# A change to a kernel

A Trainium2 kernel in raw Bass for eight cores. Each change is traced through the code before it is run; then its result is given, and at the end why.

## The inputs

From the reference program:

~~~python
D_MODEL = 1024
BATCH = 8
SEQ = 8192
DEPTH = 2
CHUNK = 128
GMLP_WIDTH = D_MODEL // 2
SGU_GROUPS = 4
SGU_GROUP_WIDTH = GMLP_WIDTH // SGU_GROUPS
DIFF_HEADS = 4
DIFF_HEAD_DIM = D_MODEL // 16
DIFF_QK_WIDTH = 2 * DIFF_HEADS * DIFF_HEAD_DIM
DIFF_V_WIDTH = DIFF_HEADS * 2 * DIFF_HEAD_DIM
ROPE_DIM = DIFF_HEAD_DIM // 4
ROPE_THETA = 500000.0
Q_BLOCK = 128
CONV_WIDTH = D_MODEL // 2
CONV_K = 3
N_BRANCHES = 3
BRANCH_WIDTH = 512
IN_WIDTH = 2 * GMLP_WIDTH + 2 * DIFF_QK_WIDTH + DIFF_V_WIDTH + 3 * CONV_WIDTH + N_BRANCHES * D_MODEL
D_FF = ((8 * D_MODEL // 3 + 255) // 256) * 256
ALPHA = (2 * DEPTH) ** 0.25
BETA = (8 * DEPTH) ** -0.25
EPS = 1e-5
MAX_POS_OFFSET = 4096
kernel_name = "hybrid_gmlp_diffattn_shortconv_deepnorm"
def setup_inputs(seed: int = 0) -> dict:
    key = jax.random.key(seed)
    ks = jax.random.split(key, 24)
    f32 = jnp.float32
    def nrm(k, shape, fan_in, scale=1.0):
        return jax.random.normal(k, shape, f32) * (scale * fan_in ** -0.5)
    def gain(k, shape):
        return 1.0 + 0.01 * jax.random.normal(k, shape, f32)
    def small(k, shape, s=0.01):
        return s * jax.random.normal(k, shape, f32)
    x = jax.random.normal(ks[0], (BATCH, SEQ, D_MODEL), f32)
    positions = (jax.random.randint(ks[1], (BATCH, 1), 0, MAX_POS_OFFSET, dtype=jnp.int32)
                 + jnp.arange(SEQ, dtype=jnp.int32)[None, :])
    return {
        "x": x,
        "positions": positions,
        "w_in": nrm(ks[2], (DEPTH, D_MODEL, IN_WIDTH), D_MODEL),
        "w_sgu": nrm(ks[3], (DEPTH, SGU_GROUPS, CHUNK, CHUNK), CHUNK),
        "b_sgu": gain(ks[4], (DEPTH, SGU_GROUPS, CHUNK)),
        "sgu_ln_g": gain(ks[5], (DEPTH, GMLP_WIDTH)),
        "sgu_ln_b": small(ks[6], (DEPTH, GMLP_WIDTH)),
        "lambda_q1": small(ks[7], (DEPTH, DIFF_HEAD_DIM), 0.1),
        "lambda_k1": small(ks[8], (DEPTH, DIFF_HEAD_DIM), 0.1),
        "lambda_q2": small(ks[9], (DEPTH, DIFF_HEAD_DIM), 0.1),
        "lambda_k2": small(ks[10], (DEPTH, DIFF_HEAD_DIM), 0.1),
        "subln_g": gain(ks[11], (DEPTH, 2 * DIFF_HEAD_DIM)),
        "conv_w": nrm(ks[12], (DEPTH, CONV_WIDTH, CONV_K), CONV_K),
        "w_branch": nrm(ks[13], (DEPTH, N_BRANCHES, BRANCH_WIDTH, D_MODEL), BRANCH_WIDTH),
        "w_o": nrm(ks[14], (DEPTH, D_MODEL, D_MODEL), D_MODEL, BETA),
        "ln1_g": gain(ks[15], (DEPTH, D_MODEL)),
        "ln1_b": small(ks[16], (DEPTH, D_MODEL)),
        "w_gate_up": nrm(ks[17], (DEPTH, D_MODEL, 2 * D_FF), D_MODEL),
        "w_down": nrm(ks[18], (DEPTH, D_FF, D_MODEL), D_FF, BETA),
        "ln2_g": gain(ks[19], (DEPTH, D_MODEL)),
        "ln2_b": small(ks[20], (DEPTH, D_MODEL)),
    }
~~~

## The kernel

This version passes the check below. Parts that the changes do not touch are left out, as marked.

~~~python
import contextlib
import math
import numpy as np
import concourse.bass as bass
import concourse.mybir as mybir
from concourse.bass_utils import run_bass_kernel_spmd
F32 = mybir.dt.float32
BF16 = mybir.dt.bfloat16
I32 = mybir.dt.int32
AF = mybir.ActivationFunctionType
ALU = mybir.AluOpType
AX = mybir.AxisListType
ENGS = ("pe", "act", "dve", "pool", "sp")
D = 1024
KC = 8
DEPTH = 2
TT = 512
DFF = 2816
NFF = 22
ALPHA = (2 * DEPTH) ** 0.25
EPS = 1e-5
ROPE_THETA = 500000.0
N_CORES = 8
BLK_LEN = [4096] * 8 + [4608] * 8 + [4096] * 2 + [4096] * 11 + [2816] * 8 + [2048]
NBLK = len(BLK_LEN)
BLK_OFF = [0]
for _x in BLK_LEN:
    BLK_OFF.append(BLK_OFF[-1] + _x)
WCOLS = BLK_OFF[-1]
SLOT = 4608
NSLOT = 3
NKV = 4
VW = 130
SM_L = 48
SM_LN1G, SM_LN1B, SM_LN2G, SM_LN2B, SM_SUBG, SM_CONV = 0, 8, 16, 24, 32, 33
SM_FS = 96
SM_TRI = 98
SM_ID = SM_TRI + 128
SM_WSG = SM_ID + 128
NSM = SM_WSG + DEPTH * 512
RW_L = 1920
RW_G, RW_B, RW_BS, RW_LAM, RW_SG = 0, 512, 1024, 1536, 1792
NRW = DEPTH * RW_L
MAGIC = 12582912.0
TWO_PI = 2.0 * math.pi
CW1 = 6.28125
CW2 = TWO_PI - CW1
PI_LO = 3.1415925
class Buf:
    __slots__ = ("name", "w", "r")
    def __init__(self, name=""):
        self.name = name
        self.w = {}
        self.r = {}
class Op:
    __slots__ = ("eng", "fn", "deps", "signals", "dma_key", "tok", "idx", "tag", "cost", "late", "table", "narrow")
class Prog:
    def __init__(self):
        self.ops = []
        self.dma_count = {}
        self.tag = ""
    def op(self, eng, fn, reads=(), writes=(), dma_key=None, cost=200, late=0, table="", narrow=False):
        o = Op()
        o.eng = eng
        o.fn = fn
        o.dma_key = dma_key
        o.signals = False
        o.tag = self.tag
        o.cost = cost
        o.late = late
        o.table = table
        o.narrow = narrow
        o.idx = len(self.ops)
        deps = set()
        for b in reads:
            deps.update(b.w.values())
        for b in writes:
            deps.update(b.w.values())
            deps.update(b.r.values())
        o.deps = deps
        key = ("dma", dma_key) if dma_key is not None else eng
        for b in reads:
            b.r[key] = o.idx
        for b in writes:
            b.w[key] = o.idx
        if dma_key is not None:
            n = self.dma_count.get(dma_key, 0) + 1
            self.dma_count[dma_key] = n
            o.tok = (("dma", dma_key), 16 * n)
        else:
            o.tok = None
        self.ops.append(o)
        if eng == "pe":
            self.last_pe = o.idx
        return o
    @staticmethod
    def _skip(p, o):
        return p.dma_key is None and o.dma_key is None and p.eng == "pe" and o.eng == "pe"
    def order(self):
        ops = self.ops
        n = len(ops)
        preds = [set(o.deps) for o in ops]
        last_pe = None
        last_key = {}
        runs = [[], []]
        kind = None
        for o in ops:
            if o.eng == "pe":
                if last_pe is not None:
                    preds[o.idx].add(last_pe)
                last_pe = o.idx
            if o.dma_key is not None:
                if o.dma_key in last_key:
                    preds[o.idx].add(last_key[o.dma_key])
                last_key[o.dma_key] = o.idx
            if o.table:
                k = o.table == "gelu"
                if k != kind:
                    runs = [runs[1], []]
                    kind = k
                preds[o.idx].update(runs[0])
                runs[1].append(o.idx)
        left = [len(p) for p in preds]
        succ = [[] for _ in ops]
        for i in range(n):
            for d in preds[i]:
                succ[d].append(i)
        ready = [0.0] * n
        free = {e: 0.0 for e in ENGS}
        soon = {e: [] for e in ENGS}
        later = {e: [] for e in ENGS}
        per = {e: [] for e in ENGS}
        table = ""
        wide = True
        wire = {e: 0.0 for e in ENGS}
        for o in ops:
            if left[o.idx] == 0:
                later[o.eng].append((0.0, o.idx))
        done = 0
        while done < n:
            best, be = None, None
            for e in ENGS:
                if soon[e]:
                    t = free[e]
                elif later[e]:
                    t = max(free[e], min(later[e])[0])
                else:
                    continue
                if best is None or t < best:
                    best, be = t, e
            keep = []
            for x in later[be]:
                if x[0] <= best:
                    soon[be].append(x[1])
                else:
                    keep.append(x)
            later[be] = keep
            i = min(soon[be])
            soon[be].remove(i)
            o = ops[i]
            per[be].append(o)
            c = o.cost
            if o.table and o.table != table:
                c += 1283
                table = o.table
            if be == "pe" and o.narrow == wide:
                c += 120
                wide = not o.narrow
            free[be] = best + c
            if o.dma_key is not None:
                wire[be] = max(wire[be], best + c) + o.late - 2000
                fin = wire[be] + 2000
            else:
                fin = best + c + o.late
            for j in succ[i]:
                p = ops[j]
                if i not in p.deps or (p.eng == be and o.dma_key is None):
                    r = best + c
                else:
                    r = fin + (150 if p.eng == "pe" else 95)
                if r > ready[j]:
                    ready[j] = r
                left[j] -= 1
                if left[j] == 0:
                    later[p.eng].append((ready[j], j))
            done += 1
        self.span = max(free.values())
        return per
    def resolve(self):
        ops = self.ops
        self.per = self.order()
        for o in ops:
            for d in o.deps:
                p = ops[d]
                if p.dma_key is None and not self._skip(p, o):
                    p.signals = True
        cnt = {e: 0 for e in ENGS}
        for e in ENGS:
            for o in self.per[e]:
                if o.dma_key is None and o.signals:
                    cnt[e] += 1
                    o.tok = (e, cnt[e])
        self.waits = [None] * len(ops)
        for e in ENGS:
            wd = {}
            for o in self.per[e]:
                need = {}
                for d in o.deps:
                    p = ops[d]
                    if self._skip(p, o) or p.tok is None:
                        continue
                    sk, v = p.tok
                    if v > need.get(sk, 0):
                        need[sk] = v
                ws = []
                for sk, v in need.items():
                    if v > wd.get(sk, 0):
                        wd[sk] = v
                        ws.append((sk, v))
                self.waits[o.idx] = ws
        return cnt
    def emit(self, nc, final_wait_tokens=()):
        self.resolve()
        sem_keys = list(ENGS) + [("dma", k) for k in self.dma_count]
        with contextlib.ExitStack() as st:
            sems = {}
            for k in sem_keys:
                nm = "s_" + (k if isinstance(k, str) else "d_" + str(k[1]))
                sems[k] = st.enter_context(nc.semaphore(nm))
            block = st.enter_context(nc.Block())
            per = self.per
            waits = self.waits
            def run(engine_name, eng):
                for o in per[engine_name]:
                    for s, v in waits[o.idx]:
                        eng.wait_ge(sems[s], v)
                    ins = o.fn(eng)
                    if o.dma_key is not None:
                        ins.then_inc(sems[("dma", o.dma_key)], 16)
                    elif o.signals:
                        ins.then_inc(sems[o.eng], 1)
                if engine_name == "sp":
                    for (s, v) in final_wait_tokens:
                        eng.wait_ge(sems[s], v)
            @block.tensor
            def _(e):
                run("pe", e)
            @block.scalar
            def _(e):
                run("act", e)
            @block.vector
            def _(e):
                run("dve", e)
            @block.gpsimd
            def _(e):
                run("pool", e)
            @block.sync
            def _(e):
                run("sp", e)
def build_program(S, lambda_inits):
    NT = S // TT
    NS = DEPTH * NT
    nc = bass.Bass("TRN2", target_bir_lowering=False)
    P = Prog()
    xT_d = nc.dram_tensor("xT", [D, S], F32, kind="ExternalInput").ap()
    pos_d = nc.dram_tensor("pos", [1, S], I32, kind="ExternalInput").ap()
    wst_d = nc.dram_tensor("wst", [DEPTH, 128, WCOLS], F32, kind="ExternalInput").ap()
    sm_d = nc.dram_tensor("sm", [128, NSM], F32, kind="ExternalInput").ap()
    rw_d = nc.dram_tensor("rw", [1, NRW], F32, kind="ExternalInput").ap()
    outT_d = nc.dram_tensor("outT", [D, S], F32, kind="ExternalOutput").ap()
    wbf_d = nc.dram_tensor("wbf", [DEPTH, 128, WCOLS], BF16, kind="Internal").ap()
    cs_d = nc.dram_tensor("cs", [128, 2, S], F32, kind="Internal").ap()
    kt_d = nc.dram_tensor("ktc", [DEPTH, 4, 128, S], BF16, kind="Internal").ap()
    qt_d = nc.dram_tensor("qtc", [2, 4, 128, TT], BF16, kind="Internal").ap()
    vv_d = nc.dram_tensor("vvc", [DEPTH, NT, 128, 4, 4 * VW], BF16, kind="Internal").ap()
    x1_d = nc.dram_tensor("x1f", [D, S], F32, kind="Internal").ap()
    x1b_d = nc.dram_tensor("x1b", [D, S], BF16, kind="Internal").ap()
# ... lines 278 to 282 left out
    with st:
        def sb(name, shape, dt):
            return st.enter_context(nc.sbuf_tensor(name, shape, dt))
        wring = sb("wring", [128, NSLOT, SLOT], BF16)
# ... lines 287 to 308 left out
        at = sb("at", [128, 2, 2, 128], F32)
# ... lines 310 to 313 left out
        NPG = 58
# ... lines 315 to 353 left out
        pp = [st.enter_context(nc.psum_tensor("pp%d" % i, [128, 1024], F32)) for i in range(4)]
# ... lines 355 to 364 left out
        pt_b = [Buf("pt%d" % i) for i in range(4)]
        at_b = [[Buf("at%d%d" % (i, k)) for k in range(2)] for i in range(2)]
        atq_b = [Buf("atq0"), Buf("atq1")]
        yn_b = [Buf("yn0"), Buf("yn1")]
# ... lines 369 to 385 left out
        def size(ap):
            k = 1
            for x in ap.shape[1:]:
                k *= x
            return k
        def whole(ap):
            k = 1
            for x in ap.shape:
                k *= x
            return k
        def dma(eng, out, in_, key, reads=(), writes=()):
            return P.op(eng, lambda e: e.dma_start(out=out, in_=in_), reads=reads, writes=writes, dma_key=key, cost=900 if eng == "pool" else 70, late=2000 + whole(out) * (4 if eng == "pool" and "w" in key else 2) // 330)
        def act(out, in_, func, reads, writes, scale=1.0, bias=None, accum=None):
            kw = {"scale": scale}
            if bias is not None:
                kw["bias"] = bias
            if accum is not None:
                kw["accum_out"] = accum
            tab = "gelu" if func == AF.Gelu else "ln" if func == AF.Ln else "exp" if func in (AF.Exp, AF.Tanh) else ""
            P.op("act", lambda e: e.activation(out=out, in_=in_, func=func, **kw), reads=reads, writes=writes,
                 cost=180 + 0.82 * size(out) + (190 if func == AF.Identity or accum is not None else 0), table=tab)
        def tt(eng, out, a, b, op, reads, writes):
            c = size(out)
            P.op(eng, lambda e: e.tensor_tensor(out=out, in0=a, in1=b, op=op), reads=reads, writes=writes,
                 cost=(600 if c < 8 else 100 + 2.3 * c) if eng == "pool" else 150 + 1.15 * c)
        def stt(out, a, scalar, b, op0, op1, reads, writes):
            P.op("dve", lambda e: e.scalar_tensor_tensor(out=out, in0=a, scalar=scalar, in1=b, op0=op0, op1=op1), reads=reads, writes=writes, cost=200 + size(out))
        def ts(out, a, s1, s2, op0, op1, reads, writes):
            c = 150 + 0.75 * size(out)
            if op1 is None:
                P.op("dve", lambda e: e.tensor_scalar(out=out, in0=a, scalar1=s1, scalar2=None, op0=op0), reads=reads, writes=writes, cost=c)
            else:
                P.op("dve", lambda e: e.tensor_scalar(out=out, in0=a, scalar1=s1, scalar2=s2, op0=op0, op1=op1), reads=reads, writes=writes, cost=c)
        def copy(eng, out, in_, reads, writes):
            P.op(eng, lambda e: e.tensor_copy(out=out, in_=in_), reads=reads, writes=writes, cost=150 + 0.6 * size(out))
        def recip(out, in_, reads, writes):
            P.op("dve", lambda e: e.reciprocal(out=out, in_=in_), reads=reads, writes=writes, cost=170)
        def fill(out, v, writes):
            P.op("dve", lambda e: e.memset(out, v), writes=writes, cost=200 + 0.5 * size(out))
        def mm(out, lhsT, rhs, start, stop, reads, bank, loose=False, narrow=False):
            c = (56 if narrow else 0.42 * size(out) + 2)
            if loose:
                P.op("pe", lambda e: e.matmul(out, lhsT=lhsT, rhs=rhs, start=start, stop=stop, skip_group_check=True), reads=reads, writes=[bank], cost=c, late=180)
            else:
                P.op("pe", lambda e: e.matmul(out, lhsT=lhsT, rhs=rhs, start=start, stop=stop), reads=reads, writes=[bank], cost=c, late=180, narrow=narrow)
        gp_state = {"i": 0}
        def gp_bank():
            i = gp_state["i"] % 2
            gp_state["i"] += 1
            return gb[i], gb_b[i]
        dma("sp", smt[:], sm_d[:, 0:SM_TRI], "c_sm", writes=[const_b])
        fill(cst[:], 0.0, [const_b])
        fill(cst[:, 0:1], 4.0 * EPS, [const_b])
        fill(cst[:, 8:10], -0.5, [const_b])
        fill(onesb[:], 1.0, [const_b])
        fill(carry[:], 0.0, [carry_b])
        fill(brow[:], 0.0, [const_b])
        fill(vst[:], 1.0, vst_b)
        RC = 1024
        tmpr = arena[:, 0:16, :].bitcast(F32).rearrange("p a c -> p (a c)")
        posi = arena[:, 16:20, :].bitcast(I32).rearrange("p a c -> p (a c)")
        rope_b = pg[0:20]
        def rope_chunk(r0):
            n = min(RC, S - r0)
            ang = tmpr[:, 0:n]
            kk = tmpr[:, RC:RC + n]
            yy = tmpr[:, 2 * RC:2 * RC + n]
            zz = tmpr[:, 3 * RC:3 * RC + n]
            tls = [csd_b[t] for t in range(r0 // TT, (r0 + n) // TT)]
            dma("sp", posi[:, 0:n], pos_d[:, r0:r0 + n].partition_broadcast(128), "c_p", writes=rope_b)
            copy("dve", ang, posi[:, 0:n], rope_b, rope_b)
            ts(ang, ang, smt[:, SM_FS:SM_FS + 1], None, ALU.mult, None, rope_b + [const_b], rope_b)
            ts(kk, ang, 1.0 / TWO_PI, MAGIC, ALU.mult, ALU.add, rope_b, rope_b)
            ts(kk, kk, -MAGIC, None, ALU.add, None, rope_b, rope_b)
            stt(yy, kk, -CW1, ang, ALU.mult, ALU.add, rope_b, rope_b)
            stt(yy, kk, -CW2, yy, ALU.mult, ALU.add, rope_b, rope_b)
            ts(zz, yy, PI_LO, -PI_LO, ALU.min, ALU.max, rope_b, rope_b)
            act(zz, zz, AF.Sin, rope_b, rope_b)
            dma("sp", cs_d[:, 1, r0:r0 + n], zz, "c_cs", reads=rope_b, writes=tls)
            ts(yy, yy, math.pi / 2, None, ALU.add, None, rope_b, rope_b)
            ts(kk, yy, math.pi, None, ALU.is_gt, None, rope_b, rope_b)
            stt(yy, kk, -TWO_PI, yy, ALU.mult, ALU.add, rope_b, rope_b)
            ts(ang, yy, PI_LO, -PI_LO, ALU.min, ALU.max, rope_b + tls, rope_b)
            act(ang, ang, AF.Sin, rope_b, rope_b)
            dma("sp", cs_d[:, 0, r0:r0 + n], ang, "c_cs", reads=rope_b, writes=tls)
        def setup():
# ... lines 472 to 483 left out
            for l in range(DEPTH):
# ... lines 485 to 505 left out
                act(lv[:, 386:388], lv[:, 384:386], AF.Exp, lb_, lb_)
                stt(cst[:, 1 + l:2 + l], lv[:, 387:388], -li, lv[:, 386:387], ALU.add, ALU.subtract, lb_, [const_b])
                ts(gsf[:, l, :], gsf[:, l, :], 1.0 - li, None, ALU.mult, None, [const_b], [const_b])
        def lt(s):
            return s // NT, s % NT
        def blocks_of(s):
            d = s - 1 if 0 <= s - 1 < NS else None
            i = s + 1 if 0 <= s + 1 < NS else None
            out = []
            if d is not None:
                out += [(lt(d)[0], b) for b in range(8, 18)]
            if i is not None:
                out += [(lt(i)[0], b) for b in (37, 2, 3, 0, 1, 4)]
            if d is not None:
                out += [(lt(d)[0], b) for b in range(18, 37)]
            if i is not None:
                out += [(lt(i)[0], b) for b in (5, 6, 7)]
            return out
# ... lines 524 to 528 left out
        for l_, b_ in wseq:
            if l_ == 0 and b_ not in cast_order:
                cast_order.append(b_)
        def cast_first(n):
            for b_ in cast_order[0:n]:
                src = slice(BLK_OFF[b_], BLK_OFF[b_ + 1])
                dma("pool", wbf_d[0, :, src], wst_d[0, :, src], "wc%d" % b_, writes=[wbf_b[0][b_]])
            del cast_order[0:n]
        def wblock(l, b):
            n = wst_["n"]
            wst_["n"] += 1
            assert wseq[n] == (l, b)
            while wst_["emitted"] <= min(n + NSLOT - 1, len(wseq) - 1):
                k = wst_["emitted"]
                l_, b_ = wseq[k]
                s_ = k % NSLOT
                src, slot = slice(BLK_OFF[b_], BLK_OFF[b_ + 1]), wring[:, s_, 0:BLK_LEN[b_]]
                dma("sp", slot, wbf_d[l_, :, src], "w%d" % s_, reads=[wbf_b[l_][b_]], writes=[wslot_b[s_]])
                wst_["emitted"] += 1
            return wring[:, n % NSLOT, :], wslot_b[n % NSLOT]
        def w8(l, b):
            wv, wb = wblock(l, b)
            return wv[:, 0:4096].rearrange("p (kc c) -> p kc c", kc=KC), wb
        bgq = []
        for l in range(1, DEPTH):
            for b in range(NBLK):
                for o0 in range(0, BLK_LEN[b], 1024):
                    bgq.append((l, b, BLK_OFF[b] + o0, min(1024, BLK_LEN[b] - o0)))
        bgn = {"i": 0}
        def background(upto):
            while bgn["i"] < min(upto, len(bgq)):
                l, b, c0, n = bgq[bgn["i"]]
                r = bgn["i"] % 4
                o = dma("pool", wbf_d[l, :, c0:c0 + n], wst_d[l, :, c0:c0 + n], "bg%d" % r, writes=[wbf_b[l][b], bgk_b[r]])
                o.deps.add(P.last_pe)
                bgn["i"] += 1
        bgk_b = [Buf("bgk%d" % i) for i in range(4)]
        steps = []
        for s in range(NS):
            l, t = lt(s)
            for c in range(4):
                for h in range(2):
                    for kb in range(t + 1):
                        diag = kb == t
                        steps.append((s, c, h, kb, 2 if diag and h == 0 else 4, kb == 0, diag))
        per_slot = [sum(1 for x in steps if x[0] == s) for s in range(NS)]
        qready = set()
        kvready = set()
        kvn = {"i": 0}
        tails = []
        def kvload(upto):
            while kvn["i"] <= min(upto, len(steps) - 1):
                i = kvn["i"]
                kvn["i"] += 1
                s, c, h, kb, nk, first, diag = steps[i]
                l = lt(s)[0]
                assert (l, kb) in kvready
                r = i % NKV
                dma("sp", kring[:, r, :], kt_d[l, c, :, kb * TT:(kb + 1) * TT], "kk%d" % r, reads=[ktd_b[l][kb]], writes=[kslot_b[r]])
                dma("sp", vring[:, r, :], vv_d[l, kb, :, c, :], "kv%d" % r, reads=[vvd_b[l][kb]], writes=[vslot_b[r]])
        def qk(i):
            s, c, h, kb, nk, first, diag = steps[i]
            assert s in qready
            r = i % NKV
            for half in range(nk // 2):
                for k2 in range(2):
                    kt = 2 * half + k2
                    for hh in range(2):
                        mm(pp[half][:, hh * 512 + k2 * 256:hh * 512 + k2 * 256 + 256],
                           kring[hh * 64:(hh + 1) * 64, r, kt * 128:(kt + 1) * 128],
                           q2[hh * 64:(hh + 1) * 64, s % 2, c, h * 256:(h + 1) * 256],
                           True, True, [kslot_b[r], q_b[s % 2]], sh_b[half], narrow=True)
            for half in range(nk // 2):
                p_ = (2 * i + half) % 4
                act(pt[:, p_, :], pp[half][:], AF.Exp, [sh_b[half]], [pt_b[p_]], scale=0.125)
                if diag and half == nk // 2 - 1:
                    v = pt[:, p_, :].rearrange("p (h a c) -> p h a c", h=2, a=4)[:, :, 0:4:3, :]
                    tt("dve", v, v, tri4[:], ALU.mult, [pt_b[p_], const_b], [pt_b[p_]])
        def pv(i):
            s, c, h, kb, nk, first, diag = steps[i]
            r = i % NKV
            todo = []
            for kt in range(nk):
                for hh in range(2):
                    for qs in range(2):
                        if diag and kt == nk - 1 and qs == 0:
                            continue
                        todo.append((kt, hh, qs))
            lastof = {}
            for k, (kt, hh, qs) in enumerate(todo):
                lastof[(hh, qs)] = k
            for k, (kt, hh, qs) in enumerate(todo):
                p_ = (2 * i + kt // 2) % 4
                o = hh * 512 + (kt % 2) * 256 + qs * 128
                mm(ob[qs][:, hh * 256:hh * 256 + 129], pt[:, p_, o:o + 128], vring[:, r, kt * VW:kt * VW + 129],
                   first and kt == 0 and hh == 0, diag and lastof[(hh, qs)] == k, [vslot_b[r], pt_b[p_]], ob_b[qs], loose=True)
        hd = {"n": 0}
        def post_head(i):
            s, c, h, kb, nk, first, diag = steps[i]
            l = lt(s)[0]
            n = hd["n"] % 2
            hd["n"] += 1
            tb = [tin_b[n]]
            for qs in range(2):
                rec = tin[:, n, 2 * qs:2 * qs + 2]
                recip(rec, ob[qs][:, 128:385:256], [ob_b[qs]], tb)
                ts(tin[:, n, 4 + qs:5 + qs], tin[:, n, 2 * qs + 1:2 * qs + 2], cst[:, 1 + l:2 + l], None, ALU.mult, None, tb + [const_b], tb)
                ts(at[:, n, qs, :], ob[qs][:, 0:128], tin[:, n, 2 * qs:2 * qs + 1], None, ALU.mult, None, tb + [ob_b[qs]], [at_b[n][qs]])
                stt(at[:, n, qs, :], ob[qs][:, 256:384], tin[:, n, 4 + qs:5 + qs], at[:, n, qs, :], ALU.mult, ALU.add, tb + [ob_b[qs], at_b[n][qs]], [at_b[n][qs]])
            for qs in range(2):
                act(atq[:, qs, :], at[:, n, qs, :], AF.Square, [at_b[n][qs]], [atq_b[qs], tin_b[n]], accum=tin[:, n, 6 + qs:7 + qs])
            ts(tin[:, n, 8:10], tin[:, n, 6:8], 1.0 / 128, EPS, ALU.mult, ALU.add, tb, tb)
            tt("pool", tin[:, n, 10:12], tin[:, n, 8:10], cst[:, 8:10], ALU.pow, tb + [const_b], tb)
            for qs in range(2):
                stt(yn[:, n, qs, :], at[:, n, qs, :], tin[:, n, 10 + qs:11 + qs], gsf[:, l, :], ALU.mult, ALU.mult, [at_b[n][qs], const_b] + tb, [yn_b[n]])
            tails.append([s, c, h, n, 0, 0.0])
        def tail(x):
            s, c, h, n = x[0:4]
            bk, bb = gp_bank()
            for qs in range(2):
                mm(bk[:, qs * 128:(qs + 1) * 128], yn[:, n, qs, :], idb[:], True, True, [yn_b[n], const_b], bb)
            act(yb_ap[s % 2][:, c, h * 256:(h + 1) * 256], bk[:, 0:256], AF.Copy, [bb], [yb_b[s % 2][c]])
        def age(steps_, mms):
            for x in tails:
                x[4] += steps_
                x[5] += mms
            while tails and (tails[0][4] >= 2 or tails[0][5] >= 32.0):
                tail(tails.pop(0))
        def flush_tails(s):
            while tails and tails[0][0] <= s:
                tail(tails.pop(0))
        def attn_step(i):
            s, c, h, kb, nk, first, diag = steps[i]
            if i == 0:
                kvload(2)
                qk(0)
            kvload(i + 3)
            if i + 1 < len(steps):
                qk(i + 1)
            age(1, 0.0)
            pv(i)
            if diag:
                post_head(i)
        def group(bk, bb, pairs, extra=()):
            n = len(pairs)
            for k, (lh, rh, rd) in enumerate(pairs):
                mm(bk, lh, rh, k == 0, k == n - 1, list(rd) + list(extra), bb)
        def xchunks(wv3, lo, xi, wb):
            return [(wv3[:, kc, lo:lo + 128], xb3[:, xi, kc, :], [xb_b[xi][kc], wb]) for kc in range(KC)]
        def ln_copies(oc, xi, sq_ap, sq_b):
            copy("dve", xb3[:, xi, oc, :], Bx[:, oc, :], [B_b[oc]], [xb_b[xi][oc]])
            act(sq_ap[:, oc, :], Bx[:, oc, :], AF.Square, [B_b[oc]], [sq_b[oc]])
        mean, rstd, msq = lnf_ap[:, 0, :], lnf_ap[:, 1, :], lnf_ap[:, 2, :]
        def ln_stats(xi, sq_ap, sq_b):
            bs, bsb = gp_bank()
            group(bs, bsb, [(onesb[:], xb3[:, xi, kc, :], [xb_b[xi][kc], const_b]) for kc in range(KC)])
            bq, bqb = gp_bank()
            group(bq, bqb, [(onesb[:], sq_ap[:, kc, :], [sq_b[kc], const_b]) for kc in range(KC)])
            ts(mean, bs, 1.0 / D, None, ALU.mult, None, [bsb], [lnf_b[0]])
            tt("dve", msq, mean, mean, ALU.mult, [lnf_b[0]], [lnf_b[2]])
            stt(msq, bq, 1.0 / D, msq, ALU.mult, ALU.subtract, [bqb, lnf_b[2]], [lnf_b[2]])
        def ln_rstd():
            act(rstd, msq, AF.Ln, [lnf_b[2], const_b], [lnf_b[1]], bias=cst[:, 0:1])
            act(rstd, rstd, AF.Exp, [lnf_b[1]], [lnf_b[1]], scale=-0.5)
        def ln_apply(kc, l, g_col, b_col, xi, dst):
# ... lines 694 to 702 left out
            else:
# ... lines 704 to 706 left out
                if l == DEPTH - 1:
                    out_toks.append(o.tok)
                else:
                    copy("dve", xb3[:, xi, kc, :], ostg_ap[:, r, :], [ostg_b[r]], [xb_b[xi][kc]])
        qt_v = qt_d.rearrange("a c (h g r) s -> a (c h) g r s", h=2, g=4)
        kt_v = kt_d.rearrange("l c (h g r) s -> l (c h) g r s", h=2, g=4)
        def plain_group(wv3, wb, g, xi, store):
            bk, bb = gp_bank()
            group(bk, bb, xchunks(wv3, g * 128, xi, wb))
            act(kst_ap[:, g, :], bk, AF.Copy, [bb], [kst_b[g]])
            store("act", g)
        def turn_group(wv3, wb, lo, xi, rt, rtb, ci):
            bk, bb = gp_bank()
            group(bk, bb, xchunks(wv3, lo, xi, wb))
            tt("dve", rt, bk, cst_t[:, ci, :], ALU.mult, [bb, cs_b], [rtb])
        def turn_add(r, store):
            tt("pool", kst_ap[:, 0, :], rt1_ap[:, r, :], rt2_ap[:, r, :], ALU.add, [rt1_b[r], rt2_b[r]], [kst_b[0]])
            store("sp", 0)
        def load_x(i):
            l, t = lt(i)
            xi = i % 3
            if l == 0:
                P.op("pool", lambda e: e.dma_start(out=xb3[:, xi, :, :], in_=xT_v[:, :, t * TT:(t + 1) * TT]), writes=xb_b[xi], dma_key="xb%d" % xi, cost=950, late=8000)
            else:
                dma("sp", xb3[:, xi, :, :], x1b_v[:, :, t * TT:(t + 1) * TT], "xl%d" % xi, reads=[x1bd_b[t]], writes=xb_b[xi])
            if t == 0:
                dma("sp", gbc[:], rw_d[:, l * RW_L:l * RW_L + 1024].rearrange("o (a c) -> o a c", a=2).partition_broadcast(128), "c_gb", writes=[gbc_b])
        def load_res(d, oc):
            l, t = lt(d)
            if l == 0:
                dma("sp", res[:, oc % 3, :], xT_v[:, oc, t * TT:(t + 1) * TT], "rs%d" % (oc % 3), writes=[res_b[oc % 3]])
            else:
                dma("sp", res[:, oc % 3, :], x1_v[:, oc, t * TT:(t + 1) * TT], "rs%d" % (oc % 3), reads=[x1d_b[t]], writes=[res_b[oc % 3]])
        def dense(s):
# ... lines 741 to 749 left out
            if d is not None:
# ... lines 751 to 757 left out
                for oc in range(8):
# ... lines 759 to 773 left out
                    tt("pool", mt_ap[:, 0, :], mt_ap[:, 0, :], mt_ap[:, 2, :], ALU.add, [mt_b[0], mt_b[2]], [mt_b[0]])
                    tt("pool", mg_ap[:, oc, :], mt_ap[:, 0, :], mt_ap[:, 1, :], ALU.add, [mt_b[0], mt_b[1]], [mg_b[oc]])
                P.tag = "w_o_ln1"
                for oc in range(8):
# ... lines 778 to 780 left out
                    group(bk, bb, [(wv3[:, kc, (oc % 4) * 128:(oc % 4 + 1) * 128], mg_ap[:, kc, :], [mg_b[kc], wb]) for kc in range(KC)])
                    stt(Bx[:, oc, :], res[:, oc % 3, :], 2.0 * ALPHA, bk, ALU.mult, ALU.add, [res_b[oc % 3], bb], [B_b[oc]])
                    if oc + 3 < 8:
                        load_res(d, oc + 3)
                    ln_copies(oc, xd, sq1_ap, sq1_b)
                    yield 8
            if i is not None:
                P.tag = "w_q"
                wv, wb = wblock(il, 37)
# ... lines 790 to 793 left out
                wv3, wb = w8(il, 2)
                def store_q(eng, g):
                    dma(eng, qt_v[ip, :, g], kst_ap[:, g, :], "qw%d" % g, reads=[kst_b[g]], writes=[qtd_b[ip]])
                def store_k(eng, g):
                    dma(eng, kt_v[il, :, g, :, it * TT:(it + 1) * TT], kst_ap[:, g, :], "kw%d" % g, reads=[kst_b[g]], writes=[ktd_b[il][it]])
                turn_group(wv3, wb, 0, xi, rt1_ap[:, 0, :], rt1_b[0], 0)
                turn_add(0, store_q)
# ... lines 801 to 804 left out
                dma("sp", q2[:, ip, :, :], qt_d[ip].rearrange("c p s -> p c s"), "ql%d" % ip, reads=[qtd_b[ip]], writes=[q_b[ip]])
                qready.add(i)
            if d is not None:
                P.tag = "ln1"
                ln_stats(xd, sq1_ap, sq1_b)
                yield 16
            todo1 = [lambda: ln_rstd()] + [(lambda kc: lambda: ln_apply(kc, dl, SM_LN1G, SM_LN1B, xd, None))(kc) for kc in range(8)] if d is not None else []
            if i is not None:
                P.tag = "w_k"
                wv3, wb = w8(il, 3)
# ... lines 815 to 821 left out
                todo1 = todo1[5:]
            if i is not None:
                P.tag = "cluster"
                wv3, wb = w8(il, 0)
                for sub in range(4):
# ... lines 827 to 830 left out
                    act(vtr, bk, AF.Gelu, [bb], vtb)
                    P.op("dve", (lambda r, vtr: lambda e: e.bn_stats(out=vtin[:, r, 0:6], in_=vtr))(r, vtr), reads=vtb, writes=vsb, cost=690)
                    P.op("dve", (lambda r: lambda e: e.bn_aggr(out=vtin[:, r, 6:8], in_=vtin[:, r, 0:6]))(r), reads=vsb, writes=vsb)
                    ts(vtin[:, r, 8:9], vtin[:, r, 7:8], EPS, None, ALU.add, None, vsb, vsb)
                    tt("pool", vtin[:, r, 9:10], vtin[:, r, 8:9], cst[:, 8:9], ALU.pow, vsb + [const_b], vsb)
                    stt(vtr, vtr, vtin[:, r, 6:7], gbc[:, 0, :], ALU.subtract, ALU.mult, vtb + vsb + [gbc_b], vtb)
                    stt(vb_ap[:, sub, :], vtr, vtin[:, r, 9:10], gbc[:, 1, :], ALU.mult, ALU.add, vtb + vsb + [gbc_b], [vb_b[sub]])
                wv3, wb = w8(il, 1)
                for j in range(4):
# ... lines 840 to 851 left out
                dma("sp", vv_d[il, it], vst[:].rearrange("p c a e -> p c (a e)"), "vw", reads=vst_b, writes=[vvd_b[il][it]])
                kvready.add((il, it))
                for g in range(4):
                    bk, bb = gp_bank()
# ... lines 856 to 863 left out
            if d is not None:
                P.tag = "ffn_gu"
                for jb in range(11):
                    wv3, wb = w8(dl, 18 + jb)
                    for jj in range(2):
                        j = 2 * jb + jj
                        r = j % 2
                        bk, bb = gp_bank()
                        group(bk, bb, xchunks(wv3, 2 * jj * 128, xd, wb))
                        act(th_ap[:, r, :], bk, AF.Tanh, [bb], [th_b[r]], scale=0.5)
                        stt(tg_ap[:, r, :], th_ap[:, r, :], 1.0, bk, ALU.add, ALU.mult, [th_b[r], bb], [tg_b[r], bb])
                        yield 8
                        bk, bb = gp_bank()
                        group(bk, bb, xchunks(wv3, (2 * jj + 1) * 128, xd, wb))
                        tt("dve", hm_ap[:, j, :], tg_ap[:, r, :], bk, ALU.mult, [tg_b[r], bb], [hm_b[j]])
                        yield 8
                P.tag = "down_ln2"
                for oc in range(8):
                    wv, wb = wblock(dl, 29 + oc)
                    wv3 = wv[:, 0:2816].rearrange("p (kc c) -> p kc c", kc=NFF)
                    bk, bb = gp_bank()
                    for kc in range(NFF):
                        mm(bk, wv3[:, kc, :], hm_ap[:, kc, :], kc == 0, kc == NFF - 1, [hm_b[kc], wb], bb)
                        if kc in (6, 14):
                            yield 8
                    stt(Bx[:, oc, :], Bx[:, oc, :], 2.0 * ALPHA, bk, ALU.mult, ALU.add, [B_b[oc], bb], [B_b[oc]])
                    ln_copies(oc, xd, sq2_ap, sq2_b)
                    yield 6
                if dl == DEPTH - 1:
                    dst = (outT_v, dt_, [])
                else:
                    dst = (x1_v, dt_, [x1d_b[dt_]])
                todo2 = [lambda: ln_stats(xd, sq2_ap, sq2_b), lambda: None, lambda: ln_rstd()]
                todo2 += [(lambda kc: lambda: ln_apply(kc, dl, SM_LN2G, SM_LN2B, xd, dst))(kc) for kc in range(8)]
                cost2 = [16] + [0] * 10
            else:
                todo2, cost2 = [], []
            if i is not None:
                P.tag = "w_conv"
                sml = il * SM_L
                for ci in range(12):
                    j, kind = ci // 3, ci % 3
                    if ci % 4 == 0:
                        wv3, wb = w8(il, 5 + ci // 4)
                    bk, bb = gp_bank()
                    group(bk, bb, xchunks(wv3, (ci % 4) * 128, xi, wb))
                    if kind == 0:
                        act(cgc_ap, bk, AF.Copy, [bb], [cgc_b])
                    elif kind == 1:
                        copy("pool", hcv[:, 0:2], carry[:, il, j, :], [carry_b], raw_b)
                        tt("dve", hcv[:, 2:514], cgc_ap, bk, ALU.mult, [cgc_b, bb], raw_b)
                        copy("pool", carry[:, il, j, :], hcv[:, 512:514], raw_b, [carry_b])
                        w0, w1, w2 = (smt[:, sml + SM_CONV + j * 3 + k:sml + SM_CONV + j * 3 + k + 1] for k in range(3))
                        ts(cacc_ap, hcv[:, 0:512], w0, None, ALU.mult, None, raw_b + [const_b], [cacc_b])
                        stt(cacc_ap, hcv[:, 1:513], w1, cacc_ap, ALU.mult, ALU.add, raw_b + [const_b, cacc_b], [cacc_b])
                        stt(cacc_ap, hcv[:, 2:514], w2, cacc_ap, ALU.mult, ALU.add, raw_b + [const_b, cacc_b], [cacc_b])
                    else:
                        tt("dve", yc_ap[ip][:, j, :], cacc_ap, bk, ALU.mult, [cacc_b, bb], [yc_b[ip][j]])
                    extra = 0
                    if todo2 and ci >= 1:
                        todo2.pop(0)()
                        extra = cost2.pop(0)
                    yield 8 + extra
            for f in todo2:
                f()
            if d is not None and dl < DEPTH - 1:
                dma("act", x1b_v[:, :, dt_ * TT:(dt_ + 1) * TT], xb3[:, xd, :, :], "x1b%d" % xd, reads=xb_b[xd], writes=[x1bd_b[dt_]])
            if not (i is not None):
                yield 16
        nstep = 0
        bg_lo = min(2, NT - 3)
        bg_steps = sum(per_slot[bg_lo:NT - 2])
        bg_lo_step = sum(per_slot[0:bg_lo])
# ... lines 937 to 944 left out
        for s in range(-1, NS + 1):
# ... lines 946 to 951 left out
            k = 0
            while live or rem_s:
                if rem_s and (not live or acc >= rem_d / rem_s):
                    rem_d -= acc
                    acc = 0.0
# ... lines 957 to 959 left out
                    if bg_lo <= s < NT - 2:
                        background(math.ceil(len(bgq) * (nstep - bg_lo_step) / bg_steps))
                    continue
                c = next(gen, None)
# ... lines 964 to 969 left out
                if s < 1:
                    cast_first(2)
                if early and s < 1 and k % 4 == 0:
                    early.pop(0)()
            while early and (s == 0 or len(early) > (S // RC) // 2):
                early.pop(0)()
        fin = {}
        for s_, v_ in out_toks:
            fin[s_] = max(fin.get(s_, 0), v_)
        P.emit(nc, final_wait_tokens=list(fin.items()))
    build_program.last_prog = P
    return nc, len(P.ops)
def _wstream(w_in, w_branch, w_o, w_gate_up, w_down):
    def fm(cols):
        K = cols.shape[0]
        return cols.reshape(K // 128, 128, cols.shape[1]).transpose(1, 0, 2).reshape(128, -1)
# ... lines 986 to 996 left out
    for j in range(4):
        for src in (cg, xc, bg):
            conv_cols.append(src[:, j * 128:(j + 1) * 128])
    conv = np.concatenate(conv_cols, axis=1)
    turned = [c * 128 + h * 64 + 16 * g + r for g in range(4) for c in range(4) for h in range(2) for r in range(16)]
# ... lines 1002 to 1017 left out
        parts.append(fm(np.concatenate(cols, axis=1)))
# ... lines 1019 to 1024 left out
def _const_tables():
    tri = (np.arange(128)[:, None] <= np.arange(128)[None, :]).astype(np.float32)
    fs = np.zeros((128,), np.float32)
    inv_freq = (np.float32(ROPE_THETA) ** (-np.arange(0, 16, 2, dtype=np.float32) / np.float32(16))).astype(np.float32)
    for p in range(128):
        r = p % 16
        fs[p] = -inv_freq[r] if r < 8 else inv_freq[r - 8]
    return tri, fs
# ... lines 1033 to 1059 left out
_CACHE = {}
# ... lines 1061 to 1064 left out
    key = S
    if key not in _CACHE:
# ... lines 1067 to 1078 left out
def kernel(**inputs):
    x = np.asarray(inputs["x"])
    B, S, _ = x.shape
    assert B == N_CORES
    return run_cores(inputs, N_CORES, S)
~~~

## The check

Each version is built for the chip and then run in the instruction-level simulator with its race detector on. The run must end, and the outputs must be finite and agree with the reference within bounds. A version can fail by a data race, a semaphore race, a deadlock, NaN or inf, wrong values, a read of memory that it has not written, or a refusal by the build. The simulator fills memory that was never written with NaN and refuses most reads of bytes that still belong to an earlier tile.

## Change 1, to the kernel above

~~~diff
--- before.py
+++ after.py
@@ -53,12 +53,13 @@
         self.w = {}
         self.r = {}
 class Op:
-    __slots__ = ("eng", "fn", "deps", "signals", "dma_key", "tok", "idx", "tag", "cost", "late", "table", "narrow")
+    __slots__ = ("eng", "fn", "deps", "signals", "dma_key", "tok", "idx", "tag", "cost", "late", "table", "narrow", "unit")
 class Prog:
     def __init__(self):
         self.ops = []
         self.dma_count = {}
         self.tag = ""
+        self.unit = 0
     def op(self, eng, fn, reads=(), writes=(), dma_key=None, cost=200, late=0, table="", narrow=False):
         o = Op()
         o.eng = eng
@@ -70,6 +71,7 @@
         o.late = late
         o.table = table
         o.narrow = narrow
+        o.unit = self.unit if eng == "pe" else None
         o.idx = len(self.ops)
         deps = set()
         for b in reads:
@@ -100,15 +102,13 @@
         ops = self.ops
         n = len(ops)
         preds = [set(o.deps) for o in ops]
-        last_pe = None
         last_key = {}
         runs = [[], []]
         kind = None
+        units = {}
         for o in ops:
             if o.eng == "pe":
-                if last_pe is not None:
-                    preds[o.idx].add(last_pe)
-                last_pe = o.idx
+                units.setdefault(o.unit, []).append(o.idx)
             if o.dma_key is not None:
                 if o.dma_key in last_key:
                     preds[o.idx].add(last_key[o.dma_key])
@@ -120,11 +120,23 @@
                     kind = k
                 preds[o.idx].update(runs[0])
                 runs[1].append(o.idx)
-        left = [len(p) for p in preds]
+        jobs = []
+        job_of = [None] * n
+        for o in ops:
+            if o.eng != "pe":
+                job_of[o.idx] = len(jobs)
+                jobs.append([o.idx])
+            elif units[o.unit][0] == o.idx:
+                for i in units[o.unit]:
+                    job_of[i] = len(jobs)
+                jobs.append(units[o.unit])
+        left = [0] * len(jobs)
         succ = [[] for _ in ops]
         for i in range(n):
             for d in preds[i]:
-                succ[d].append(i)
+                if job_of[d] != job_of[i]:
+                    succ[d].append(i)
+                    left[job_of[i]] += 1
         ready = [0.0] * n
         free = {e: 0.0 for e in ENGS}
         soon = {e: [] for e in ENGS}
@@ -133,11 +145,11 @@
         table = ""
         wide = True
         wire = {e: 0.0 for e in ENGS}
-        for o in ops:
-            if left[o.idx] == 0:
-                later[o.eng].append((0.0, o.idx))
+        for j, job in enumerate(jobs):
+            if left[j] == 0:
+                later[ops[job[0]].eng].append((0.0, j))
         done = 0
-        while done < n:
+        while done < len(jobs):
             best, be = None, None
             for e in ENGS:
                 if soon[e]:
@@ -155,35 +167,44 @@
                 else:
                     keep.append(x)
             later[be] = keep
-            i = min(soon[be])
-            soon[be].remove(i)
-            o = ops[i]
-            per[be].append(o)
-            c = o.cost
-            if o.table and o.table != table:
-                c += 1283
-                table = o.table
-            if be == "pe" and o.narrow == wide:
-                c += 120
-                wide = not o.narrow
-            free[be] = best + c
-            if o.dma_key is not None:
-                wire[be] = max(wire[be], best + c) + o.late - 2000
-                fin = wire[be] + 2000
-            else:
-                fin = best + c + o.late
-            for j in succ[i]:
-                p = ops[j]
-                if i not in p.deps or (p.eng == be and o.dma_key is None):
-                    r = best + c
+            j = min(soon[be])
+            soon[be].remove(j)
+            done += 1
+            for i in jobs[j]:
+                o = ops[i]
+                per[be].append(o)
+                c = o.cost
+                if o.table and o.table != table:
+                    c += 1283
+                    table = o.table
+                if be == "pe":
+                    best = max(best, ready[i])
+                    if o.narrow == wide:
+                        c += 120
+                        wide = not o.narrow
+                free[be] = best + c
+                if o.dma_key is not None:
+                    wire[be] = max(wire[be], best + c) + o.late - 2000
+                    fin = wire[be] + 2000
                 else:
-                    r = fin + (150 if p.eng == "pe" else 95)
-                if r > ready[j]:
-                    ready[j] = r
-                left[j] -= 1
-                if left[j] == 0:
-                    later[p.eng].append((ready[j], j))
-            done += 1
+                    fin = best + c + o.late
+                for k in succ[i]:
+                    p = ops[k]
+                    if i not in p.deps or (p.eng == be and o.dma_key is None):
+                        r = best + c
+                    else:
+                        r = fin + (150 if p.eng == "pe" else 95)
+                    if r > ready[k]:
+                        ready[k] = r
+                    q = job_of[k]
+                    left[q] -= 1
+                    if left[q] == 0:
+                        at, off = 0.0, 0.0
+                        for m in jobs[q]:
+                            at = max(at, ready[m] - off)
+                            off += ops[m].cost
+                        later[p.eng].append((at, q))
+                best += c
         self.span = max(free.values())
         return per
     def resolve(self):
@@ -429,7 +450,10 @@
             else:
                 P.op("pe", lambda e: e.matmul(out, lhsT=lhsT, rhs=rhs, start=start, stop=stop), reads=reads, writes=[bank], cost=c, late=180, narrow=narrow)
         gp_state = {"i": 0}
+        def new_unit():
+            P.unit += 1
         def gp_bank():
+            new_unit()
             i = gp_state["i"] % 2
             gp_state["i"] += 1
             return gb[i], gb_b[i]
@@ -590,6 +614,7 @@
             s, c, h, kb, nk, first, diag = steps[i]
             assert s in qready
             r = i % NKV
+            new_unit()
             for half in range(nk // 2):
                 for k2 in range(2):
                     kt = 2 * half + k2
@@ -614,6 +639,7 @@
                         if diag and kt == nk - 1 and qs == 0:
                             continue
                         todo.append((kt, hh, qs))
+            new_unit()
             lastof = {}
             for k, (kt, hh, qs) in enumerate(todo):
                 lastof[(hh, qs)] = k
@@ -886,6 +912,7 @@
                         mm(bk, wv3[:, kc, :], hm_ap[:, kc, :], kc == 0, kc == NFF - 1, [hm_b[kc], wb], bb)
                         if kc in (6, 14):
                             yield 8
+                            new_unit()
                     stt(Bx[:, oc, :], Bx[:, oc, :], 2.0 * ALPHA, bk, ALU.mult, ALU.add, [B_b[oc], bb], [B_b[oc]])
                     ln_copies(oc, xd, sq2_ap, sq2_b)
                     yield 6
~~~

### Trace

1. The hunks in order.
 - `Op.__slots__` and `Prog.__init__` gain `unit`, and `op` stamps `P.unit` on pe ops.
 - `order` drops the `last_pe` chain and collects pe ops in `units`.
 - `jobs`/`job_of` make one job per unit and one per other op. `left` now counts job-level edges.
 - The main loop pops a job, emits all its ops and computes a start time `at`.
 - `new_unit` is called in `gp_bank`, `qk`, `pv`, and after the two yields inside `down_ln2`.
 - No tensor, bank, shape or semaphore is added.

2. Names and indices. `at` inside `order` is a float local to that method; the SBUF tensor `at` belongs to `build_program`. The inner `k` runs over `succ[i]`. `ready[i]` is per op and `left[q]` per job, and each retained edge adds one and removes one. Edges inside a job are dropped on both sides, and the job list keeps program order, so they still hold.

3. Can contracting units make a cycle? Every dependency points to a lower index, so a cycle needs a foreign op between two ops of one unit. `qk` issues all its matmuls before its `act` calls. `pv` issues only matmuls. `group` runs directly after `gp_bank` at the printed call sites. In `down_ln2` the parts kc 0..6, 7..14 and 15..21 are three units, split at the yields where an attention step may enter. The printed units are contiguous, so the question closes. The bodies of the cluster loops and part of `setup` are left out and carry no claim.

4. Is PSUM accumulation still ordered? Each matmul has `writes=[bank]`, and `deps.update(b.w.values())` adds the bank's previous pe writer. That edge stays in `preds`. For the two `gb` banks, the three down units on one bank stay in sequence, and a tail that takes the other bank does not touch it. For `ob_b[0]` and `ob_b[1]`, `pv(i)` follows `pv(i-1)`, so the matmul with `first and kt == 0 and hh == 0` still comes first in its bank. Score matmuls chain through `sh_b[0]`. The has_written state of a bank sees the old order, so this closes.

5. Does `_skip` remain valid? It omits pe-on-pe waits. The Trainium skill's TensorE page says matmuls start and complete in program order, here the emitted order. Jobs are emitted topologically, so a skipped dependency is always earlier in the stream. The tokens in `resolve` are counted along `self.per`, the new order, so each wait names its producer's real count.

6. What else relied on pe ops issuing in index order? The reader record does: `b.r[key] = o.idx` with `key = eng`. It keeps one pe reader per buffer, the highest index. A later writer gets `deps.update(b.r.values())`, which is that one op. Two pe readers of one buffer get no edge between them, since the reads branch takes only `b.w.values()`. Before the change `last_pe` ordered them, so a wait on the last covered all. Now it covers only those emitted before the last.

7. Buffers with one reading unit. `kslot_b[r]` is read by `qk(i)` alone, `vslot_b[r]` and `pt_b` by `pv(i)`, `yn_b[n]` by one tail. `q_b` is read by many `qk` units, but these chain through `sh_b[0]`. A down block has one output and one bank chain. All of these close.

8. Buffers with several reading units. `wslot_b[s]` is read by every group of its block. For block (il, 0) there are four `sub` groups, each on the next of two banks. The replacing load is issued from `wblock`: with n the following block, it emits k = n+2, whose slot is (n+2)%3 = (n-1)%3, the block just used. Its pe dependency is only the last matmul of the block's last group. The question becomes whether the third group can be emitted after the fourth.

9. With no tail between them, groups g0..g3 of block 0 use A, B, A, B. g2 needs the reader of g0 and g3 the reader of g1. Those finish in the same order, so no inversion arises there. A tail changes this in a block with yields between its groups. `tail` also calls `gp_bank`, and `age` runs it from attention steps between yields. Take, in such a block, g1 on A, a tail on B, g2 on A, g3 on B.
 - g2 has a bank dependency on the op that evacuates g1.
 - g3 has a bank dependency on the tail's `AF.Copy`.
 - The two banks form separate chains and nothing links g2 to g3.

10. Do the times favour g3? In an FFN block that evacuation is, or waits for, an `AF.Tanh` with table "exp", so `preds[o.idx].update(runs[0])` holds it behind every op of the previous gelu run, and a table change adds 1283 in the model. The Copy has table "" and no such restraint. While that evacuation waits, g2 is absent from `soon["pe"]`. Once the tail is evacuated g3 enters, and `min(soon[be])` picks it because g2 is not a candidate. A late tail, waiting for `yn_b` through the pool `pow`, reverses the balance on the other bank. FFN blocks (gate, up, gate, up) and gate/projection blocks with several groups offer the same pattern. A complete run has NS slots with many tails each, so an inversion is very likely somewhere, though the exact model times cannot be formed from printed lines alone.

11. After an inversion, the sp load waits for g3's semaphore count. g2 stands later in the PE stream and still reads `wring[:, s]`. The DMA page says ordering comes from completion semaphores, and no other printed token ties this load to g2: its other dependencies are the slot's previous DMA and `wbf_b`. The sequencer may happen to wait on something later, but no line requires it. The write of `wring` and the read by g2 are then unordered.

12. The same loss reaches `xb_b[xi][kc]`, which many groups read before `ln_copies` or `ln_apply` rewrites it. Reads by other engines follow suit: `cs_b` has several DVE readers whose order used to follow the PE order.

13. Weighing. Cycles, accumulation flags, skipped waits and token counts close. The open fault is the single pe reader kept per buffer once unit order is free, met first as a weight slot reload against a group that was passed over. It depends on the modelled schedule having at least one inversion inside a block, which the two bank chains and the tails make probable. The forecast is a data race on SBUF, reported before any value comparison.

Verdict before the run: it fails with a data race (chance of passing: 22 in 100).

### Result

The version failed with a data race.

~~~text
RaceCondition: Single-core race (core 0)
READ(wring) without proper synchronization with prior op WRITE(wring) that updates s_d_w2 to 64, but this READ only waited on s_d_w2 >= 48. The prior op is SDMA packets on HWDGE queue of SP (qSPDynamicHW) engines 0,1,2,3,4,5,6,7,8,9,10,11,12,13,14,15 (#59 on engine 0).
Prior Instruction I-154957 :  SP DMACopy out=[dt.bfloat16@wring_set+9216:[[13824, 128], [1, 4096]]] in=[dt.bfloat16@wbf_set+12288:[[147456, 128], [1, 4096]]] queue=qSPDynamicHW mode=Copy oob_is_err=True cce_op=AluOpType.bypass single_packet=False ant_dge_precooked=True  update:S[s_d_w2]+=16
Current Instruction I-428 :  PE Matmult out=[dt.float32@pp3_set:[[1024, 128], [1, 512]]] in=[dt.bfloat16@xb3_set:[[12288, 128], [1, 512]], dt.bfloat16@wring_set+9472:[[13824, 128], [1, 128]]] start_tensor_calc=True stop_tensor_calc=False tile_size=(128, 128) tile_position=(0, 0) 
~~~

## Trying a fix

Steps 6, 8 and 11 found this. `I-428` reads slot 2 at column 256: `ci` 10, block 7, load 48. Load 64 brings block 3, waiting only for `ci` 11, which overtook. `Buf.r` must keep readers of every unit; other engines' reorderable readers need the same.

~~~diff
--- before.py
+++ after.py
@@ -82,8 +82,10 @@
         o.deps = deps
         key = ("dma", dma_key) if dma_key is not None else eng
+        rkey = key if dma_key is not None else (eng, o.unit) if eng == "pe" else o.idx
         for b in reads:
-            b.r[key] = o.idx
+            b.r[rkey] = o.idx
         for b in writes:
             b.w[key] = o.idx
+            b.r.clear()
         if dma_key is not None:
             n = self.dma_count.get(dma_key, 0) + 1
@@ -211,9 +213,16 @@
         ops = self.ops
         self.per = self.order()
+        pos = {o.idx: k for k, o in enumerate(self.per["pe"])}
         for o in ops:
+            last = None
             for d in o.deps:
                 p = ops[d]
                 if p.dma_key is None and not self._skip(p, o):
-                    p.signals = True
+                    if p.eng != "pe":
+                        p.signals = True
+                    elif last is None or pos[d] > pos[last.idx]:
+                        last = p
+            if last is not None:
+                last.signals = True
         cnt = {e: 0 for e in ENGS}
         for e in ENGS:
~~~

A writer now depends on every unit that read its buffer, so load 64 waits for `ci` 10 and `ci` 11 in either order. A write may clear `r`, because later writers depend on it through `w`. Only the last emitted pe dependency signals, which covers earlier ones and limits the `pe` count. Remaining risks are a unit made non-contiguous by left-out lines, more signals on other engines, and a second race hidden by the first. These leave moderate doubt. Chance of passing: 77 in 100.

The patched version passed the check.

The run confirms that the two hunks together remove the race and end with right values; the patched version was not run on a chip. It is a cure and keeps the free unit order. It gives up only writes that would pass an unfinished reader of their buffer. Block 7 for load 48 rests partly on the left-out building of `wseq`.

## Why change 1 failed

The rule is that one recorded reader stands for an engine's other readers of a buffer only if it is issued after them; otherwise something else must order the next write after each of them. It comes from `b.r[key] = o.idx`, and the `last_pe` chain in `order` protected these lines before the change.

A chip can be harmed: the Trainium skill's DMA page says that a DMA's semaphore waits happen on the issuing sequencer before dispatch, and no wait before this load covers the group passed over. Whether the bytes collide in time is not run.

The trace in hindsight. The forecast was right. Step 6 decided it, with step 8's slot arithmetic. The reported place differs from the one foreseen. Step 9 says "A tail changes this", yet the reported pair needs no tail: its block closes the pass s = -1, where the first attention slot's q, k and v are only being produced. Groups 8 and 10 of `w_conv` share one bank, 9 and 11 the other. The first is freed by a DVE multiply behind the `cacc_ap` chain, the second by an `AF.Copy`, which likely let 11 go ahead. Steps 9 and 10 never traced `w_conv`. The result settles that an inversion occurs. The second places in step 12, `xb_b` and `cs_b`, are covered in the patched version, since it keeps readers of PE by unit and of the other compute engines by index; no run shows them failing. For the rewrite of `xb_b` by `ln_copies` in `down_ln2`, the lost record that step 12 names does no harm: each down group reads all 22 `hm_b` buffers, whose writes already follow every gate and up group.

To carry over. When a change frees the issue order of an engine, check every record that keeps only that engine's last reader of a buffer, and compare how quickly alternating PSUM banks are evacuated to see whether a later reader can overtake an earlier one.
